# A change to a kernel

A Trainium2 kernel in raw Bass. Each change is traced through the code before it is run; then its result is given, and at the end why.

## The inputs

From the reference program:

~~~python
D_MODEL = 1024
BATCH = 1
SEQ = 256
DEPTH = 1
N_MIXERS = 4
CHUNK = 64
CONV_K = 5
PLE_DIM = 256
GDN_QK_HEADS = 8
GDN_V_HEADS = 16
GDN_HEAD_DIM = 128
GDN_KEY_WIDTH = GDN_QK_HEADS * GDN_HEAD_DIM
GDN_VAL_WIDTH = GDN_V_HEADS * GDN_HEAD_DIM
GDN_CONV_CH = 2 * GDN_KEY_WIDTH + GDN_VAL_WIDTH
GDN_IN = GDN_CONV_CH + GDN_VAL_WIDTH + 4 * GDN_V_HEADS
M2_D_INNER = 2 * D_MODEL
M2_HEAD_DIM = 64
M2_HEADS = M2_D_INNER // M2_HEAD_DIM
M2_GROUPS = 4
M2_HEADS_PER_GROUP = M2_HEADS // M2_GROUPS
M2_STATE = 128
M2_CONV_CH = M2_D_INNER + 2 * M2_GROUPS * M2_STATE
M2_IN = M2_D_INNER + M2_CONV_CH + 2 * M2_HEADS
HG_EXPAND = 128
HG_HEADS = D_MODEL // HG_EXPAND
HG_WIDTH = HG_HEADS * HG_EXPAND
HG_IN = 5 * HG_WIDTH
GLA_HEADS = 4
GLA_KEY_WIDTH = D_MODEL // 2
GLA_VAL_WIDTH = D_MODEL
GLA_K = GLA_KEY_WIDTH // GLA_HEADS
GLA_V = GLA_VAL_WIDTH // GLA_HEADS
GLA_GATE_RANK = 16
GLA_GATE_TEMP = 16.0
GLA_IN = 2 * GLA_KEY_WIDTH + 2 * GLA_VAL_WIDTH + 2 * GLA_GATE_RANK
def setup_inputs(seed=0):
    out = dict(first_inputs(seed))
    for name, value in second_inputs(seed + 1).items():
        if name != "x":
            out[name + "_2"] = value
    return out
def setup_inputs(seed=0):
    import zlib
    import numpy as np
    out = dict(_drawn_inputs(seed))
    spreads = {}
    factors = {'gdn_norm_w': 2.805,
     'moe_b_group': 8.0,
     'moe_b_router': 4.663,
     'e_norm_2': 2.729,
     'e_g_head_2': 4.725,
     'e_s_pool_2': 5.519,
     'o_norm_2': 3.845,
     'o_g_kv_2': 8.0,
     'o_g_q_2': 8.0,
     'o_g_k_2': 8.0}
    for name, (base, spread) in spreads.items():
        noise = np.random.default_rng([zlib.crc32(name.encode()), seed]).standard_normal(out[name].shape)
        drawn = base * np.exp(spread * noise) if base else spread * noise
        out[name] = jnp.asarray(drawn.astype(out[name].dtype))
    for name, factor in factors.items():
        out[name] = (out[name] * factor).astype(out[name].dtype)
    return out
~~~

## The kernel

This version passes the check below. Parts that the changes do not touch are left out, as marked.

~~~python
import numpy as np
import concourse.bass as bass
from concourse import mybir
F32 = mybir.dt.float32
ALU = mybir.AluOpType
ACT = mybir.ActivationFunctionType
AX, AXY = mybir.AxisListType.X, mybir.AxisListType.XY
P = 128
T = 256
NT = T // P
D = 1024
KT = D // P
UC = 256
QKH, VH, HD = 8, 16, 128
# ... lines 15 to 18 left out
AH, AD = 4, 256
POOL_WINDOWS = (2, 4, 8, 16)
CH, CD = 16, 64
IH, IDIM = 4, 64
CAP = 32
GRP = 4
# ... lines 25 to 28 left out
RING = (15, 14, 13, 12, 11, 10, 4, 5, 9, 8, 7, 6, 16, 17, 0, 1, 2, 3, 18, 19)
SEL = 64
BUCKETS, MAXDIST = 32, 128
ALPHA = 2.0 ** 0.25
BIG = 1e30
LEVELS = (1, 2, 4, 8, 16)
# ... lines 35 to 53 stand in the diff
    def __init__(self, sem, base, step):
        self.sem, self.base, self.step, self.n = sem, base, step, 0
    def up(self):
        self.n += self.step
        return self.sem, self.step
# ... lines 59 to 61 left out
    def last(self):
        assert self.base + self.n > 0
        return self.sem, self.base + self.n
class Signals:
    def __init__(self, nc):
        self.nc, self.idle, self.lent = nc, {}, []
    def of(self, engine, name, step=1):
        spare = self.idle.setdefault((engine, step), [])
        sem, base = spare.pop(0) if spare else (self.nc.alloc_semaphore(name), 0)
# ... lines 71 to 79 left out
def constants():
# ... lines 81 to 91 left out
        return np.stack([ordered(before, w) for w in (0, 0, 1, 1)], 1)
# ... lines 93 to 106 left out
    common = {
        "ident": eye, "ones": np.ones((P, P)), "upto_all": i <= j,
        "columns": np.concatenate([np.tile(np.array([1e-6, 1e-5, 0.5 * -np.log(HD), 1.0, -1.0, 64e-6]), (P, 1)),
# ... lines 110 to 123 left out
def const_map(group):
    at, out = 0, {}
# ... lines 126 to 129 left out
class Build:
    def __init__(self, nc, ins, out):
        self.nc, self.ins, self.out = nc, ins, out
        self.signals = Signals(nc)
        self.multiplied = [Signal(nc.alloc_semaphore(f"slot{s}_multiplied"), 0, 1) for s in range(NSLOT)]
        self.arrived = [Signal(nc.alloc_semaphore(f"slot{s}_arrived"), 0, 16) for s in range(NSLOT)]
        self.stored = Signal(nc.alloc_semaphore("output_stored"), 0, 16)
        self.ps = nc.alloc_psum_tensor("ps", [P, 8, 512], F32)
        self.slots = nc.alloc_sbuf_tensor("slots", [P, 6, KT, UC], F32)
# ... lines 139 to 143 left out
        self.xt = nc.alloc_sbuf_tensor("xt", [P, KT, T], F32)
# ... lines 145 to 166 left out
    def bank(self, b, n=512, at=0):
        return self.ps[:, b, at:at + n]
    def four(self, b):
        return self.bank(b).rearrange("p (n j) -> p n j", n=4)
    def two(self, b, n=512):
        return self.bank(b, n).rearrange("p (n t) -> p n t", n=2)
    def col(self, k):
        return self.c["columns"][:, k:k + 1]
    def slot(self, s):
# ... lines 176 to 181 left out
        at = 0 if s == 18 else ARENA - (16 - s) * KT * UC
# ... lines 183 to 185 left out
    def fill(self, slot, unit):
        SP, filled = self.nc.sync, self.arrived[slot].n // 16
        if filled:
            SP.wait_ge(*self.multiplied[slot](filled))
        SP.dma_start(self.slot(slot), self.ins["wu"][unit]).then_inc(*self.arrived[slot].up())
    def project(self, lhs, units, halves, emptied=None, slots=(0, 1, 2, 3), base=0):
        M, groups, done = self.nc.tensor, 4 // halves, []
        for i in range(units // halves):
            cg = i % groups
            if i >= groups:
                M.wait_ge(*emptied(i - groups + 1))
            for h in range(halves):
                s = slots[(i * halves + h) % len(slots)]
                M.wait_ge(*self.arrived[s](self.multiplied[s].n + 1))
                for t in range(NT):
                    for k in range(KT):
                        q = M.matmul(self.bank(base + cg, UC, t * UC), lhs[:, h * KT + k, t * P:(t + 1) * P],
                                     self.slot(s)[:, k, :], start=(t == 0 and k == 0 and h == 0),
                                     stop=(k == KT - 1 and h == halves - 1), skip_group_check=True)
                q.then_inc(*self.multiplied[s].up())
            done.append(self.multiplied[s].last())
        return done
    def turn_tensor(self, src, ktiles, banks, turned, kept):
        M = self.nc.tensor
# ... lines 210 to 218 left out
    def turn_scalar(self, dst, ktiles, banks, turned, kept, scale=None):
        A, n = self.nc.scalar, len(banks)
# ... lines 221 to 229 left out
    def gdn(self):
        al, g, new = self.alloc, Place(), self.signals.of
# ... lines 232 to 265 left out
        g.dm, g.at = (al(n, M8) for n in ("dm", "at"))
# ... lines 267 to 298 left out
        g.gates_f, g.gates_fk = new("PE", "gates_by_feature"), new("DVE", "gates_kept")
# ... lines 300 to 309 left out
        SP, I = self.nc.sync, self.ins
# ... lines 311 to 369 left out
    def gdn_tensor(self, g):
        M, c, bank, ps = self.nc.tensor, self.c, self.bank, self.ps
        ident, hx, hq = c["ident"], g.halves, g.quarters
# ... lines 373 to 687 left out
        for cg in range(3):
# ... lines 689 to 692 left out
        for cg in range(4):
# ... lines 694 to 697 left out
        M, s, t = self.nc.tensor, OUT_SLOTS[0][cg], part // 2
# ... lines 699 to 710 left out
        M, s = self.nc.tensor, OUT_SLOTS[1][cg]
# ... lines 712 to 721 left out
        A, bank, two, col, ps, hx = self.nc.scalar, self.bank, self.two, self.col, self.ps, g.halves
# ... lines 723 to 968 left out
        V, bank, ps, hx, c = self.nc.vector, self.bank, self.ps, g.halves, self.c
# ... lines 970 to 973 left out
        wide = lambda n: self.c[n].unsqueeze(1).to_broadcast([P, 2, 256])
# ... lines 975 to 1214 left out
    def moe(self):
        al, g, new = self.alloc, Place(), self.signals.of
# ... lines 1217 to 1224 left out
        g.e1, g.e2, g.o1, g.o2 = (al(n, [P, NT, EPG]) for n in ("e1", "e2", "o1", "o2"))
# ... lines 1226 to 1244 left out
        g.loaded, g.route_in = new("SP", "moe_inputs_in", 16), new("SP", "route_inputs_in", 16)
# ... lines 1246 to 1250 left out
        g.first_half = new("PE", "first_tile_scattered")
# ... lines 1252 to 1261 left out
        g.spill_in, g.spill_hidden, g.spill_turned, g.spill_downed, g.spill_over, g.spill_silu, g.spill_kept, \
            g.spill_made, g.spill_share, g.spill_x_turned, g.spill_x_kept = (
                Signal(self.nc.alloc_semaphore(n), 0, step) for n, step in (
# ... lines 1265 to 1308 left out
        SP, I = self.nc.sync, self.ins
# ... lines 1310 to 1325 left out
        SP, I = self.nc.sync, self.ins
# ... lines 1327 to 1329 left out
        for cg, s in enumerate(GATE_SLOTS):
            self.fill(s, U_PE + cg)
        SP.wait_ge(*self.multiplied[18](self.arrived[18].n // 16))
        for at, name in ((0, "ln_g"), (1, "ln_b")):
# ... lines 1334 to 1336 left out
        M, bank, c = self.nc.tensor, self.bank, self.c
# ... lines 1338 to 1373 left out
        self.projected = [self.out_done(2), self.out_done(4)] + [
            self.multiplied[OUT_SLOTS[1][cg]].last() for cg in (1, 2, 3)]
# ... lines 1376 to 1392 left out
        M, bank = self.nc.tensor, self.bank
# ... lines 1394 to 1405 left out
    def hidden_tensor(self, g, i):
        M, bank, c, FT = self.nc.tensor, self.bank, self.c, HID // P
        for half in range(2):
            slots = self.step_slots(i, half)
# ... lines 1410 to 1438 left out
    def step_slots(self, i, j):
        slots = [RING[(12 * i + 4 * j + e) % NSLOT] for e in range(GRP)]
# ... lines 1441 to 1443 left out
    def down(self, g, i):
        M, FT = self.nc.tensor, HID // P
        slots = self.step_slots(i, 2)
# ... lines 1447 to 1463 left out
        M = self.nc.tensor
# ... lines 1465 to 1474 left out
        A = self.nc.scalar
# ... lines 1476 to 1504 left out
        A = self.nc.scalar
# ... lines 1506 to 1519 left out
        A = self.nc.scalar
# ... lines 1521 to 1525 left out
        M = self.nc.tensor
# ... lines 1527 to 1533 left out
        A, var = self.nc.scalar, g.stats[:, t, 25:26]
        n = 2 * row + t + 1
        A.wait_ge(*g.var(n))
        A.activation(var, var, ACT.Ln, bias=self.col(1)).then_inc(*g.var_ln.up())
        A.wait_ge(*g.var_ln(n))
        A.activation(var, var, ACT.Exp, scale=-0.5).then_inc(*g.var_exp.up())
    def norm_kept_scalar(self, g, row, t, bank):
        A = self.nc.scalar
        A.wait_ge(*g.route_in(3))
        A.wait_ge(*g.turned(2 * t + 1))
        for k in range(4):
            q = A.activation(self.xt[:, k, t * P:(t + 1) * P], self.bank(bank, P, k * P), ACT.Identity,
                             scale=g.lnf[:, row, 0, k:k + 1], bias=g.lnf[:, row, 1, k:k + 1])
        q.then_inc(*g.xt_kept.up())
    def norm_kept_vector(self, g, row, t, bank):
        V = self.nc.vector
# ... lines 1550 to 1556 left out
        V, st = self.nc.vector, g.stats
# ... lines 1558 to 1563 left out
        V, st, x = self.nc.vector, g.stats, self.x[:, t]
# ... lines 1565 to 1567 left out
        V, x, w, b = self.nc.vector, self.x[:, t], g.rows[:, 0], g.rows[:, 1]
# ... lines 1569 to 1579 left out
    def moe_vector(self, g):
        V, c, bank, m = self.nc.vector, self.c, self.bank, g.m
        NG = GROUPS + EXPERTS
        def v(q):
            q.then_inc(*g.step.up())
            V.wait_ge(*g.step.last())
# ... lines 1586 to 1630 left out
        lg, g1, e1, e2, o1, o2 = g.lg, g.g1, g.e1, g.e2, g.o1, g.o2
# ... lines 1632 to 1687 left out
        V, bank = self.nc.vector, self.bank
# ... lines 1689 to 1706 left out
        V = self.nc.vector
# ... lines 1708 to 1712 left out
        SP = self.nc.sync
# ... lines 1714 to 1722 left out
        M, FT, bank = self.nc.tensor, HID // P, self.bank
# ... lines 1724 to 1756 left out
        A, FT = self.nc.scalar, HID // P
# ... lines 1758 to 1771 left out
        V = self.nc.vector
# ... lines 1773 to 1807 left out
        V = self.nc.vector
# ... lines 1809 to 1825 left out
    def embed(self):
        al, g, new = self.alloc, Place(), self.signals.of
        self.top = 4352
        g.sg = al("sg", [P, 4, NT, UC])
        g.gates = new("ACT", "gates_made")
# ... lines 1831 to 1833 left out
        self.xe = self.yt[:, 0:KT, :]
# ... lines 1835 to 1840 left out
        SP = self.nc.sync
# ... lines 1842 to 1844 left out
        M, n2 = self.nc.tensor, self.norm2
# ... lines 1846 to 1862 left out
        g.projected = [self.multiplied[s].last() for s in GATE_SLOTS]
# ... lines 1864 to 1875 left out
        M = self.nc.tensor
# ... lines 1877 to 1883 left out
        A = self.nc.scalar
# ... lines 1885 to 1899 left out
        for cg in range(3):
# ... lines 1901 to 1911 left out
    def embed_vector(self, g):
        V = self.nc.vector
        for cg in range(4):
            V.wait_ge(*g.embedded_p)
            V.wait_ge(*g.gates(cg + 1))
# ... lines 1917 to 1923 left out
    def even(self):
        al, g, new = self.alloc, Place(), self.signals.of
        self.top = 0
# ... lines 1927 to 1954 stand in the diff
                                    "pooled_kept", "h_squares", "h_ln", "h_exp", "zb_kept", "za_kept"))
        (g.sums_made, g.diag_made, g.raw_made, g.step, g.raw_clear, g.abs_made, g.lf_made, g.tap, g.convolved, g.ab_made, g.top_made, g.den_made,
         g.w_made, g.hn_made, g.zb_made, g.za_made, self.even_added) = (
            new("DVE", n) for n in ("square_sums_made", "diagonal_made", "raw_made", "vector_step", "raw_cleared", "abs_made", "forget_made", "tap_done",
                                    "convolved", "a_spread", "top_made", "denominator_made", "weights_made",
                                    "hn_made", "zb_made", "za_made", "even_added"))
        self.x_turned, self.x_kept, self.x_squared, self.odd_in = (
            new("PE", "odd_raw_x_turned"), new("ACT", "odd_raw_x_kept"), new("ACT", "odd_x_squared"),
            new("SP", "odd_inputs_in", 16))
# ... lines 1964 to 1967 left out
    def even_sync(self, g):
        SP, I = self.nc.sync, self.ins
        SP.wait_ge(*self.embedded(4))
        n = const_map("pool")[1]
        SP.wait_ge(*self.multiplied[4](self.arrived[4].n // 16))
        SP.dma_start(self.slots[:, 4].rearrange("p a b -> p (a b)")[:, 0:n], I["c_pool"]).then_inc(
# ... lines 1974 to 1990 stand in the diff
    def even_tensor(self, g):
        M, c, bank = self.nc.tensor, self.c, self.bank
        g.qk_done = [self.first_unit]
        for i in range(2):
            for s in range(4):
                if (i, s) == (0, 0):
# ... lines 1997 to 2000 left out
                    q.then_inc(*g.r_spread.up())
                    continue
                if i > 0:
                    M.wait_ge(*g.raw_made(s + 1))
                M.wait_ge(*self.arrived[s](self.multiplied[s].n + 1))
                for n in range(2):
                    for k in range(KT):
                        q = M.matmul(bank(s, T, T * n), self.slots[:, s, k, n * P:(n + 1) * P],
# ... lines 2009 to 2034 stand in the diff
                q = M.matmul(bank(6 + h // 2, P, (h % 2) * T + t * P), g.ab[:, t, h], c["ident"],
# ... lines 2036 to 2041 stand in the diff
                         start=(k == 0), stop=(k == 1), skip_group_check=True)
        M.wait_ge(*g.rows_kept(2))
        for h in range(AH):
# ... lines 2045 to 2047 left out
        q.then_inc(*g.scores.up())
# ... lines 2049 to 2052 left out
        M.wait_ge(*g.kept(20))
        for t, s, b in ((0, 0, 0), (1, 0, 1), (1, 1, 2)):
            for h in range(AH):
                q = M.transpose(bank(b, P, h * P), g.ww[t][:, h, s * P:(s + 1) * P], c["ident"])
            q.then_inc(*g.w_turned.up())
        for t in range(NT):
# ... lines 2059 to 2064 left out
            q.then_inc(*g.values.up())
        M.wait_ge(*self.arrived[4](self.multiplied[4].n + 1))
        M.wait_ge(*self.arrived[5](self.multiplied[5].n + 1))
        win = c["window"].rearrange("p (g s t) -> p g s t", g=4, s=NT)
        pw = self.slots[:, 5].rearrange("p a b -> p (a b)").rearrange("p (g f n) -> p g f n", g=4, f=2)
        def pool(i):
# ... lines 2071 to 2080 stand in the diff
            M.wait_ge(*g.p_kept(i + 1))
            if i >= 2:
                M.wait_ge(*g.zb_made(i - 1))
# ... lines 2084 to 2087 left out
            q.then_inc(*(self.multiplied[5] if i == 3 else g.mixed).up())
        def turn_pooled(j):
# ... lines 2090 to 2094 left out
            q.then_inc(*g.zb_turned.up())
# ... lines 2096 to 2131 left out
        for cg in range(2):
# ... lines 2133 to 2135 left out
        for cg in range(2, 4):
# ... lines 2137 to 2141 left out
    def turn_columns(self, c):
        M = self.nc.tensor
        M.wait_ge(*self.even_added(c + 1))
        for j in range(2):
            for t in range(NT):
# ... lines 2147 to 2156 stand in the diff
                    q = M.matmul(self.bank(s, UC, t * UC), self.xe[:, k, t * P:(t + 1) * P],
                                 self.slots[:, s, k, :], start=(t == 0 and k == 0), stop=(k == KT - 1),
                                 skip_group_check=True)
            q.then_inc(*self.multiplied[s].up())
            done.append(self.multiplied[s].last())
        return done
    def even_scalar(self, g):
        A, bank = self.nc.scalar, self.bank
        r = self.rms[:, 8:8 + NT]
        A.wait_ge(*g.sums_made(1))
        A.activation(r, r, ACT.Ln, scale=1.0 / D, bias=self.col(0)).then_inc(*g.st_ln.up())
        A.wait_ge(*g.st_ln(1))
# ... lines 2169 to 2185 stand in the diff
                                 scale=r[:, t:t + 1])
            q.then_inc(*g.kept.up())
        A.wait_ge(*g.a_rows(1))
        for b in range(2):
            A.activation(g.arow[:, 2 * b:2 * b + 2], bank(6 + b).rearrange("p (h s) -> p h s", h=2),
                         ACT.Copy).then_inc(*g.rows_kept.up())
# ... lines 2192 to 2197 left out
        for n in range(4, 20):
            A.wait_ge(*g.projected[n])
# ... lines 2200 to 2202 left out
            for t in range(NT):
                q = A.activation(dst[:, t], bank(i % 4, UC, t * UC), ACT.Silu if i < 8 else ACT.Copy,
                                 scale=r[:, t:t + 1])
            q.then_inc(*g.kept.up())
        for b in range(3):
            A.wait_ge(*g.w_turned(b + 1))
            A.activation(g.wt[:, :, b], bank(b).rearrange("p (h j) -> p h j", h=AH), ACT.Copy).then_inc(
# ... lines 2210 to 2231 left out
        A.activation(g.mm[:, 5], g.mm[:, 5], ACT.Exp, scale=-0.5).then_inc(*g.h_exp.up())
        self.turn_scalar(self.yt[:, 0:8], KT, [4, 5, 6, 7], g.za_turned, g.za_kept, g.fcol(F_HEAD))
        for cg in range(4):
# ... lines 2235 to 2242 left out
    def even_vector(self, g):
        V, c, bank = self.nc.vector, self.c, self.bank
        def v(q):
            q.then_inc(*g.step.up())
            V.wait_ge(*g.step.last())
# ... lines 2248 to 2251 left out
            *g.sums_made.up())
        V.wait_ge(*g.st_exp(1))
        for t in range(NT):
# ... lines 2255 to 2261 stand in the diff
            if i > 0:
                V.wait_ge(*g.convolved(8))
            v(V.tensor_copy(g.cws[:, :, :], g.ecw[:, 8 * i:8 * i + 8, :]))
            for s in range(4):
                V.wait_ge(*g.qk_done[4 * i + s])
                if i > 0:
                    V.wait_ge(*g.convolved(2 * s + 2))
                V.tensor_tensor(g.raw[:, 2 * s:2 * s + 2, 3:3 + T], bank(s).rearrange("p (n t) -> p n t", n=2),
                                g.rrow[:, :].unsqueeze(1).to_broadcast([P, 2, T]), ALU.mult).then_inc(*g.raw_made.up())
                V.wait_ge(*g.raw_made(4 * i + s + 1))
                for tap in range(4):
                    for n in range(2):
                        j = 2 * s + n
                        o, src = g.qk[:, 8 * i + j, :], g.raw[:, j, tap:tap + T]
                        if tap == 0:
                            V.tensor_scalar(o, src, g.cws[:, j, 0:1], None, ALU.mult).then_inc(*g.tap.up())
                        else:
# ... lines 2279 to 2294 stand in the diff
        V.tensor_copy(g.ab[:, :, :, :], g.ai[:, :, :].unsqueeze(3).to_broadcast([P, NT, AH, P])).then_inc(
            *g.ab_made.up())
        V.wait_ge(*g.rows_kept(2))
        mm = g.mm
        for t in range(NT):
# ... lines 2300 to 2305 left out
            V.tensor_tensor(mm[:, 3, t], mm[:, 1, t], g.bc[:, t], ALU.subtract).then_inc(*g.top_made.up())
            V.wait_ge(*g.w_exp(t + 1))
            V.wait_ge(*g.scores(1))
# ... lines 2309 to 2325 left out
        for i in range(4):
            V.wait_ge(*(g.mix_done if i == 3 else g.mixed(i + 1)))
            cols = g.pj[:, 2, :, i * UC:(i + 1) * UC]
            V.tensor_tensor(cols, cols, bank(2 + i % 2).rearrange("p (t n) -> p t n", t=NT), ALU.mult).then_inc(
# ... lines 2330 to 2337 left out
        for i in range(4):
            V.wait_ge(*g.out_done[i])
            cols = self.x[:, :, i * UC:(i + 1) * UC]
            V.tensor_tensor(cols, cols, bank(i).rearrange("p (t n) -> p t n", t=NT), ALU.add).then_inc(
                *self.even_added.up())
    def odd(self):
        al, g, new = self.alloc, Place(), self.signals.of
        self.top = 0
# ... lines 2346 to 2352 stand in the diff
        g.tb = [al(f"tb{t}", [P, CH, (t + 1) * P]) for t in range(NT)]
        g.ck, g.ckt = al("ck", [P, NT, UC]), al("ckt", [P, 2, T])
        g.qit, g.kit, g.wi = al("qit", [P, 2, T]), al("kit", [P, T]), al("wi", [P, NT, IH])
        g.s4, g.rl, g.work, g.best = al("s4", [P, 4]), al("rl", [P, IH, T]), al("work", [P, T]), al("best", [P, 8])
        g.mask, g.sh, g.qn = al("mask", [P, NT, T]), al("sh", [P, NT, CH]), al("qn", [P, NT, CH])
        g.lgs = [al(f"lg{n}", [P, 4, T]) for n in range(2)]
        g.pt = al("weights", [P, 4, NT, P])
        g.mx, g.dn = al("mx", [P, NT, CH]), al("dn", [P, NT, CH])
# ... lines 2361 to 2370 stand in the diff
                                   "expanded", "q_sums", "k_turned", "logits_product", "weights_turned",
                                   "values_product", "out_turned"))
        (g.st_ln, g.st_exp, g.bias_kept, g.index_kept, g.c_kept, g.relu, g.c_sq, g.c_ln, g.c_exp,
# ... lines 2374 to 2391 left out
        for i in range(4):
            cols = slice(i * UC, (i + 1) * UC)
            self.nc.sync.wait_ge(*g.added(i + 1))
            self.nc.sync.dma_start(self.out.rearrange("a (n p) d -> p (a n) d", p=P)[:, :, cols],
                                   self.x[:, :, cols]).then_inc(*self.stored.up())
        self.nc.sync.wait_ge(*self.stored(4))
    def odd_sync(self, g):
        SP, I = self.nc.sync, self.ins
# ... lines 2400 to 2405 left out
        for s in (4, 5):
            self.fill(s, U_UK + s - 4)
        for i in range(2):
            for s in range(4):
# ... lines 2410 to 2418 stand in the diff
            for n in range(2):
                for k in (2 * cg, 2 * cg + 1):
                    q = M.matmul(bank(5, T, n * T), self.slots[:, 5, k, n * P:(n + 1) * P], self.xt[:, k, :],
                                 start=(n == 0 and k == 0), stop=(k == KT - 1), skip_group_check=True)
            if cg == 0:
                self.turn_columns(3)
        q.then_inc(*self.multiplied[5].up())
# ... lines 2426 to 2437 stand in the diff
            q = M.matmul(bank(0, P, t * P), c["ones"], g.diag[:, t], start=True, stop=True, skip_group_check=True)
# ... lines 2439 to 2448 stand in the diff
        for t in range(NT):
            S = (t + 1) * P
            for h in range(IH):
# ... lines 2452 to 2454 left out
            q.then_inc(*g.scores.up())
        g.q_done, g.z_done, g.out_done = [], [], []
        def queries(i):
            M.wait_ge(*self.arrived[i](self.multiplied[i].n + 1))
# ... lines 2459 to 2482 left out
        def gates(part):
            u, t, k0 = part // 4, part % 4 // 2, 4 * (part % 2)
            if part % 4 == 0:
                M.wait_ge(*self.arrived[u](self.multiplied[u].n + 1))
                M.wait_ge(*(g.expand_kept(4), g.expand_kept(4), g.z_kept(2), g.raw_made(1))[u])
            for k in range(k0, k0 + 4):
                q = M.matmul(bank(g.z_banks[u], UC, t * UC), self.xt[:, k, t * P:(t + 1) * P], self.slots[:, u, k, :],
                             start=(t == 0 and k == 0), stop=(k == KT - 1), skip_group_check=True)
            if part % 4 == 3:
                q.then_inc(*self.multiplied[u].up())
                g.z_done.append(self.multiplied[u].last())
# ... lines 2494 to 2519 left out
        def values(n):
# ... lines 2521 to 2603 left out
    def odd_scalar(self, g):
        A, bank = self.nc.scalar, self.bank
        r = self.rms[:, 8:8 + NT]
        A.wait_ge(*g.sums_made(1))
        A.activation(r, r, ACT.Ln, scale=1.0 / D, bias=self.col(0)).then_inc(*g.st_ln.up())
        A.wait_ge(*g.st_ln(1))
        A.activation(r, r, ACT.Exp, scale=-0.5).then_inc(*g.st_exp.up())
        A.wait_ge(*g.bias(1))
# ... lines 2612 to 2624 stand in the diff
            if t > 0:
                A.wait_ge(*g.masked(2 * t - 1))
            for h in range(IH):
                q = A.activation(g.rl[:, h, 0:S], bank(g.pairs[t][h % 2], S, (h // 2) * S), ACT.Relu,
                                 scale=IDIM ** -0.5)
            q.then_inc(*g.relu.up())
        A.wait_ge(*g.c_kept(1))
# ... lines 2632 to 2639 left out
        A.activation(g.s4[:, 0:NT], g.s4[:, 0:NT], ACT.Exp, scale=-0.5).then_inc(*g.c_exp.up())
# ... lines 2641 to 2653 left out
        def keep_gates(u):
            A.wait_ge(*g.z_done[u])
            cols = slice(u * UC, (u + 1) * UC)
# ... lines 2657 to 2701 left out
        A.activation(qn, qn, ACT.Exp, scale=-0.5).then_inc(*g.q_exp.up())
# ... lines 2703 to 2715 left out
    def odd_vector(self, g):
        V, c, bank = self.nc.vector, self.c, self.bank
        def v(q):
            q.then_inc(*g.step.up())
            V.wait_ge(*g.step.last())
# ... lines 2721 to 2728 left out
        V.wait_ge(*g.st_exp(1))
        for t in range(NT):
            q = V.tensor_scalar(g.diag[:, t], c["ident"], r[:, t:t + 1], None, ALU.mult)
        q.then_inc(*g.diag_made.up())
        V.tensor_scalar(g.neg[:, :], r, -1.0, None, ALU.mult)
        V.scalar_tensor_tensor(g.rr[:, :], r, IH ** -0.5, r, ALU.mult, ALU.mult).then_inc(*g.rr_made.up())
        V.wait_ge(*g.index_kept(1))
        V.wait_ge(*g.r_spread(1))
# ... lines 2737 to 2742 stand in the diff
            for h in range(1, IH):
                q = V.scalar_tensor_tensor(mk, g.rl[:, h, 0:S], g.wi[:, t, h:h + 1], mk, ALU.mult, ALU.add)
                if h < IH - 1:
# ... lines 2746 to 2753 left out
            V.tensor_tensor(mk, wk, g.late[:, t, 0:S], ALU.subtract).then_inc(*g.masked.up())
# ... lines 2755 to 2782 left out
        def silu(u):
# ... lines 2784 to 2796 left out
        def gate_first(half):
            cols, heads = half_of(0, half)
# ... lines 2799 to 2801 left out
        def gate_second(half):
            cols, heads = half_of(1, half)
# ... lines 2804 to 2809 left out
        def second_rows(half):
            cols, heads = half_of(1, half)
# ... lines 2812 to 2833 left out
        for i in range(4):
            V.wait_ge(*g.out_done[i])
            cols = self.x[:, :, i * UC:(i + 1) * UC]
# ... lines 2837 to 2850 left out
def layout(I):
    A = {}
# ... lines 2853 to 2860 left out
        heads.append(np.stack([pack_units(q)[0, 0] for q in parts]))
    cols = lambda w: pack_units(w)[0]
    halves = lambda w: pack_units(w).transpose(1, 0, 2, 3, 4).reshape(-1, P, KT, UC)
    wide = lambda w: w.reshape(2, P, D).transpose(1, 0, 2).reshape(P, KT, UC)
# ... lines 2865 to 2869 left out
    g0, e1 = 5 * D, 5 * D + 2 * AH
    o = I["o_w_in_2"][0]
    ck, ki = D, D + 512
    units = np.concatenate([
        np.concatenate(heads), halves(I["gdn_w_out"][0]),
# ... lines 2875 to 2891 stand in the diff
    feat = lambda v: v.reshape(-1, P).T
    A["feat"] = np.concatenate([feat(I["e_norm_2"][0]), feat(I["o_norm_2"][0]), feat(I["e_g_head_2"][0]),
                                feat(I["e_s_pool_2"][0]), feat(I["o_g_kv_2"][0]),
# ... lines 2895 to 2906 left out
    I = {k: np.asarray(v) for k, v in inputs.items()}
    A = layout(I)
    for k in KEEP:
        A[k] = I[k]
# ... lines 2911 to 2920 left out
    A = arrays_of(inputs)
# ... lines 2922 to 2926 left out
~~~

## The check

Each version is built for the chip and then run in the instruction-level simulator with its race detector on. The run must end, and the outputs must be finite and agree with the reference within bounds. A version can fail by a data race, a semaphore race, a deadlock, NaN or inf, wrong values, a read of memory that it has not written, or a refusal by the build. The simulator fills memory that was never written with NaN and refuses most reads of bytes that still belong to an earlier tile.

## Change 1, to the kernel above

~~~diff
--- before.py
+++ after.py
@@ -35,19 +35,19 @@
 NSLOT = 20
 GATE_SLOTS = (15, 14, 13, 12)
 TAKEN = -2.0 ** 126
-ARENA = 27500
+ARENA = 29600
 U_GDN = 0
 U_GOUT = U_GDN + 3 * QKH
 U_MOE = U_GOUT + 8
 U_PE = U_MOE + 3 * EXPERTS
 U_POOL = U_PE + 5
 U_EIN = U_POOL + 1
-U_EOUT = U_EIN + 28
+U_EOUT = U_EIN + 27
 U_OIN = U_EOUT + 8
 U_OOUT = U_OIN + 8
 U_UK = U_OOUT + 4
-U_CKV = U_UK + 2
-UNITS = U_CKV + 2
+U_QI = U_UK + 2
+UNITS = U_QI + 1
 F_ENORM, F_ONORM, F_HEAD, F_POOL, F_KV, F_Q, F_K = 0, 8, 16, 24, 32, 34, 35
 FEATS = 36
 class Signal:
@@ -1927,28 +1927,31 @@
         g.late_at = al("late", [P, const_map("late")[1]])
         self.const_views("late", g.late_at)
         self.const_views("pool", self.slots[:, 4].rearrange("p a b -> p (a b)"))
-        g.ecw, g.wif, g.bif = al("ecw", [P, 16, 4]), al("wif", [P, KT, 2 * AH]), al("bif", [P, 2 * AH])
+        g.ecw, g.bif = al("ecw", [P, 16, 4]), al("bif", [P, 2 * AH])
         g.feat, g.st = al("feat", [P, FEATS]), al("st", [P, 4])
         self.even_feat, self.even_top = g.feat, self.top
-        self.wki, self.rb = al("wki", [P, KT, 132]), al("rb", [BUCKETS, CH])
+        self.wki, self.rb = al("wki", [P, KT, P]), al("rb", [BUCKETS, CH])
+        self.wkc = al("wkc", [P, KT, UC + IH])
         self.top = self.even_top
         g.qk, g.pj = al("qk", [P, 16, T]), al("pj", [P, 5, NT, D])
         g.raw, g.cws = al("raw", [P, 8, T + 3]), al("cws", [P, 8, 4])
         g.gt = al("gt", [P, NT, 2 * AH])
-        g.diag, g.rrow, g.gf = al("diag", [P, NT, P]), al("rrow", [P, T]), al("gf", [P, T])
+        g.diag, g.rrow = al("diag", [P, NT, P]), al("rrow", [P, T])
         g.lf, g.l2, g.bc, g.ai = (al(n, [P, NT, AH]) for n in ("lf", "l2", "bc", "ai"))
         g.ab, g.arow = al("ab", [P, NT, AH, P]), al("arow", [P, AH, T])
         g.ww = (al("w0", [P, AH, P]), al("w1", [P, AH, T]))
         g.wt, g.mm, g.hn = al("wt", [P, AH, 3, P]), al("mm", [P, 8, NT, AH]), al("hn", [P, NT, AH, AD])
         g.pT = al("pooled", [P, 4, T])
+        g.wvg = al("wvg", [P, KT, UC + 2 * AH])
         g.fcol = lambda at: (lambda k: g.feat[:, at + k:at + k + 1])
         g.late = self.c["late"].rearrange("p (t s) -> p t s", t=NT)
         g.loaded = new("SP", "even_inputs_in", 16)
-        (g.r_spread, g.gates_f, g.gates, g.sums, g.a_rows, g.scores, g.w_turned, g.values, g.pooled, g.mixed, g.zb_turned,
+        g.values_in = new("SP", "first_values_weights_in", 16)
+        (g.r_spread, g.values_gates, g.sums, g.a_rows, g.scores, g.w_turned, g.values, g.pooled, g.mixed, g.zb_turned,
          g.za_turned) = (
-            new("PE", n) for n in ("norms_spread", "gates_by_feature", "gates", "gate_sums", "a_rows", "scores", "weights_turned",
+            new("PE", n) for n in ("norms_spread", "values_and_gates", "gate_sums", "a_rows", "scores", "weights_turned",
                                    "values_product", "pooled", "pool_mixed", "zb_turned", "za_turned"))
-        (g.st_ln, g.st_exp, g.rrow_kept, g.gf_kept, g.abs_exp, g.soft_ln, g.silu, g.kept, g.rows_kept, g.m_exp,
+        (g.st_ln, g.st_exp, g.rrow_kept, g.gates_kept, g.abs_exp, g.soft_ln, g.silu, g.kept, g.rows_kept, g.m_exp,
          g.w_exp, g.w_kept, g.o_sig, g.p_kept, g.h_sq, g.h_ln, g.h_exp, g.zb_kept, g.za_kept) = (
             new("ACT", n) for n in ("st_ln", "st_exp", "norms_kept", "gates_kept", "abs_exp", "soft_ln", "qk_silu",
                                     "product_kept", "rows_kept", "m_exp", "w_exp", "weights_kept", "o_sigmoid",
@@ -1974,17 +1977,18 @@
             *self.arrived[4].up())
         SP.dma_start(g.late_at, I["c_late"]).then_inc(*g.loaded.up())
         SP.dma_start(g.ecw[:, :, :], I["ecw"]).then_inc(*g.loaded.up())
-        SP.dma_start(g.wif[:, :, :], I["w_if"]).then_inc(*g.loaded.up())
         SP.dma_start(g.bif[:, :], I["e_b_if_2"].to_broadcast([P, 2 * AH])).then_inc(*g.loaded.up())
         SP.dma_start(g.feat[:, :], I["feat"]).then_inc(*g.loaded.up())
-        for i in range(7):
-            for s in range(4):
-                self.fill(s, U_EIN + 4 + 4 * i + s)
+        for s in range(4):
+            self.fill(s, U_EIN + 4 + s)
+        SP.dma_start(g.wvg[:, :, :], I["w_vg"]).then_inc(*g.values_in.up())
+        for u in range(9, 32):
+            self.fill(u % 4, U_EIN + u - 1)
         SP.wait_ge(*g.scores(1))
         SP.dma_start(self.wki[:, :, :], I["w_ki"]).then_inc(*self.odd_in.up())
         SP.dma_start(self.rb[:, :], I["rel_bias_2"]).then_inc(*self.odd_in.up())
-        for s in (4, 5):
-            self.fill(s, U_CKV + s - 4)
+        self.fill(5, U_QI)
+        SP.dma_start(self.wkc[:, :, :], I["w_kc"]).then_inc(*self.odd_in.up())
         for i, order in enumerate(((1, 3, 0, 2), (1, 0, 3, 2))):
             for s in order:
                 self.fill(s, U_EOUT + 4 + 4 * i + s)
@@ -2009,26 +2013,23 @@
                                      self.xe[:, k, :], start=(k == 0), stop=(k == KT - 1), skip_group_check=True)
                 q.then_inc(*self.multiplied[s].up())
                 g.qk_done.append(self.multiplied[s].last())
-                if (i, s) == (0, 2):
-                    M.wait_ge(*g.loaded(5))
-                    for k in range(KT):
-                        q = M.matmul(self.ps[0:2 * AH, 4, 0:T], g.wif[:, k, :], self.xe[:, k, :], start=(k == 0),
-                                     stop=(k == KT - 1), skip_group_check=True)
-                    q.then_inc(*g.gates_f.up())
-            if i == 0:
-                M.wait_ge(*g.gf_kept(1))
-                for t in range(NT):
-                    q = M.transpose(bank(4, 2 * AH, T + 2 * AH * t), g.gf[0:2 * AH, t * P:(t + 1) * P],
-                                    c["ident"][0:2 * AH, 0:2 * AH])
-                q.then_inc(*g.gates.up())
+        M.wait_ge(*g.raw_made(8))
+        M.wait_ge(*g.values_in(1))
+        M.wait_ge(*g.rrow_kept(1))
+        for t in range(NT):
+            for k in range(KT):
+                q = M.matmul(bank(5 * t, UC + 2 * AH), self.xe[:, k, t * P:(t + 1) * P], g.wvg[:, k, :], start=(k == 0),
+                             stop=(k == KT - 1), skip_group_check=True)
+        q.then_inc(*g.values_gates.up())
+        g.projected = [g.values_gates(1)] + self.project_on(g, 1, 1)
         M.wait_ge(*g.lf_made(1))
-        M.wait_ge(*g.raw_made(8))
         for t in range(NT):
             for s in range(t + 1):
                 q = M.matmul(bank(4, AH, t * AH), c["upto_all"] if s == t else c["ones"], g.lf[:, s, :],
                              start=(s == 0), stop=(s == t), skip_group_check=True)
         q.then_inc(*g.sums.up())
-        g.projected = self.project(self.xe, 4, 1)
+        for n in (2, 3):
+            g.projected += self.project_on(g, n, 1)
         M.wait_ge(*g.ab_made(1))
         for h in range(AH):
             for t in range(NT):
@@ -2036,6 +2037,7 @@
                              start=True, stop=True, skip_group_check=True)
         q.then_inc(*g.a_rows.up())
         M.wait_ge(*g.silu(2))
+        M.wait_ge(*g.kept(1))
         for h in range(AH):
             for k in range(2):
                 M.matmul(bank(4 + h // 2, T, (h % 2) * T), g.qk[:, 2 * h + k, P:2 * P], g.qk[:, 8 + 2 * h + k, :],
@@ -2071,10 +2073,11 @@
             b = i % 2
             if i >= 2:
                 M.wait_ge(*g.p_kept(i - 1))
+            reach = P + POOL_WINDOWS[i]
             for f in range(2):
-                for s in range(NT):
-                    q = M.matmul(bank(b, T, f * T), g.pj[:, 4, s, (2 * i + f) * P:(2 * i + f + 1) * P],
-                                 win[:, i, s], start=(s == 0), stop=(s == NT - 1), skip_group_check=True)
+                for s, (at, n) in enumerate(((0, reach), (P, P))):
+                    q = M.matmul(bank(b, n, f * T + at), g.pj[:, 4, s, (2 * i + f) * P:(2 * i + f + 1) * P],
+                                 win[:, i, s, at:at + n], start=(s == 0), stop=(s == NT - 1), skip_group_check=True)
             q.then_inc(*(self.multiplied[4] if i == 3 else g.pooled).up())
         def mix(i):
             b = i % 2
@@ -2147,10 +2150,11 @@
                 q = M.transpose(self.bank(4 + c, P, j * T + t * P), self.x[:, t, (2 * c + j) * P:(2 * c + j + 1) * P],
                                 self.c["ident"])
         q.then_inc(*self.x_turned.up())
-    def project_on(self, g, n):
+    def project_on(self, g, n, count=4):
         M, done = self.nc.tensor, []
-        for s in range(4):
-            M.wait_ge(*g.kept(n + s - 3))
+        for s in range(n % 4, n % 4 + count):
+            if n > 3:
+                M.wait_ge(*g.kept(n + s - 3))
             M.wait_ge(*self.arrived[s](self.multiplied[s].n + 1))
             for t in range(NT):
                 for k in range(KT):
@@ -2169,17 +2173,23 @@
         A.activation(r, r, ACT.Exp, scale=-0.5).then_inc(*g.st_exp.up())
         A.wait_ge(*g.r_spread(1))
         A.activation(g.rrow[:, :], bank(5, T), ACT.Copy).then_inc(*g.rrow_kept.up())
-        A.wait_ge(*g.gates_f(1))
-        A.activation(g.gf[0:2 * AH, :], self.ps[0:2 * AH, 4, 0:T], ACT.Copy).then_inc(*g.gf_kept.up())
+        for i in range(2):
+            A.wait_ge(*g.convolved(8 * i + 8))
+            o = g.qk[:, 8 * i:8 * i + 8, :]
+            A.activation(o, o, ACT.Silu).then_inc(*g.silu.up())
+        A.wait_ge(*g.projected[0])
+        for t in range(NT):
+            q = A.activation(g.gt[:, t], bank(5 * t, 2 * AH, UC), ACT.Copy, scale=r[:, t:t + 1])
+        q.then_inc(*g.gates_kept.up())
+        for t in range(NT):
+            q = A.activation(g.pj[:, 0, t, 0:UC], bank(5 * t, UC), ACT.Copy, scale=r[:, t:t + 1])
+        q.then_inc(*g.kept.up())
+        A.preload_act_table_set("natural_log_exp_and_others")
         A.wait_ge(*g.abs_made(1))
         A.activation(g.l2[:, :, :], g.l2[:, :, :], ACT.Exp, scale=-1.0).then_inc(*g.abs_exp.up())
         A.wait_ge(*g.abs_exp(1))
         A.activation(g.l2[:, :, :], g.l2[:, :, :], ACT.Ln, bias=1.0).then_inc(*g.soft_ln.up())
-        for i in range(2):
-            A.wait_ge(*g.convolved(8 * i + 8))
-            o = g.qk[:, 8 * i:8 * i + 8, :]
-            A.activation(o, o, ACT.Silu).then_inc(*g.silu.up())
-        for cg in range(4):
+        for cg in range(1, 4):
             A.wait_ge(*g.projected[cg])
             for t in range(NT):
                 q = A.activation(g.pj[:, 0, t, cg * UC:(cg + 1) * UC], bank(cg, UC, t * UC), ACT.Copy,
@@ -2255,7 +2265,7 @@
             q = V.tensor_scalar(g.diag[:, t], c["ident"], r[:, t:t + 1], None, ALU.mult)
         q.then_inc(*g.diag_made.up())
         V.wait_ge(*g.raw_clear(1))
-        V.wait_ge(*g.loaded(5))
+        V.wait_ge(*g.loaded(4))
         V.wait_ge(*g.rrow_kept(1))
         fg = g.gt[:, :, AH:2 * AH]
         for i in range(2):
@@ -2279,16 +2289,11 @@
                             V.wait_ge(*g.tap(24 * i + 6 * s + 2 * (tap - 1) + n + 1))
                             V.scalar_tensor_tensor(o, src, g.cws[:, j, tap:tap + 1], o, ALU.mult, ALU.add).then_inc(
                                 *(g.convolved if tap == 3 else g.tap).up())
-            if i == 0:
-                V.wait_ge(*g.gates(1))
-                for t in range(NT):
-                    q = V.scalar_tensor_tensor(g.gt[:, t], bank(4, 2 * AH, T + 2 * AH * t), r[:, t:t + 1], g.bif[:, :],
-                                               ALU.mult, ALU.add)
-                v(q)
-                V.scalar_tensor_tensor(g.l2[:, :, :], fg, -1.0, fg, ALU.mult, ALU.max).then_inc(*g.abs_made.up())
-                V.wait_ge(*g.soft_ln(1))
-                V.scalar_tensor_tensor(g.lf[:, :, :], fg, 0.0, g.l2[:, :, :], ALU.min, ALU.subtract).then_inc(
-                    *g.lf_made.up())
+        V.wait_ge(*g.gates_kept(1))
+        v(V.tensor_tensor(g.gt[:, :, :], g.gt[:, :, :], g.bif[:, :].unsqueeze(1).to_broadcast([P, NT, 2 * AH]), ALU.add))
+        V.scalar_tensor_tensor(g.l2[:, :, :], fg, -1.0, fg, ALU.mult, ALU.max).then_inc(*g.abs_made.up())
+        V.wait_ge(*g.soft_ln(1))
+        V.scalar_tensor_tensor(g.lf[:, :, :], fg, 0.0, g.l2[:, :, :], ALU.min, ALU.subtract).then_inc(*g.lf_made.up())
         V.wait_ge(*g.sums(1))
         v(V.tensor_copy(g.bc[:, :, :], bank(4, 2 * AH).rearrange("p (t n) -> p t n", t=NT)))
         v(V.tensor_tensor(g.ai[:, :, :], g.gt[:, :, 0:AH], g.bc[:, :, :], ALU.subtract))
@@ -2346,7 +2351,8 @@
         g.late_at = al("late", [P, const_map("late")[1]])
         self.const_views("late", g.late_at)
         self.top, g.feat = self.even_top, self.even_feat
-        g.wki, g.rb = al("wki", [P, KT, 132]), al("rb", [BUCKETS, CH])
+        g.wki, g.rb = al("wki", [P, KT, P]), al("rb", [BUCKETS, CH])
+        g.wkc = al("wkc", [P, KT, UC + IH])
         g.eps, g.neg, g.rr, g.diag = al("eps", [P, 2, NT]), al("neg", [P, NT]), al("rr", [P, NT]), al("diag", [P, NT, P])
         g.pq, g.fb = al("pq", [P, 2, NT, D]), al("fb", [CH, 2 * T])
         g.xn, g.kk, g.vv = (al(n, [P, NT, D]) for n in ("xn", "kk", "vv"))
@@ -2361,10 +2367,12 @@
         g.fcol = lambda at: (lambda k: g.feat[:, at + k:at + k + 1])
         g.late = self.c["late"].rearrange("p (t s) -> p t s", t=NT)
         g.pairs = ((5, 7), (4, 6))
+        g.c_banks = (4, 1)
         g.z_banks = (6, 7, 7, 4)
         g.qT, g.kT = self.yt[:, 0:8], self.yt[:, 8:16]
         g.q_squares = g.xn[:, :, :].rearrange("p t d -> p (t d)").rearrange("p (k t) -> p k t", k=KT)
         g.bias_out, g.bias_in = (new("SP", n, 16) for n in ("bias_rows_stored", "bias_tiles_in"))
+        g.c_done, g.wi_kept = new("PE", "compressed"), new("ACT", "index_weights_kept")
         (g.r_spread, g.bias, g.index, g.scores, g.c_turned, g.expanded, g.q_sums, g.k_turned, g.logits, g.p_turned,
          g.products, g.out_turned) = (
             new("PE", n) for n in ("odd_norms_spread", "bias_rows", "index_product", "index_scores", "c_turned",
@@ -2410,9 +2418,8 @@
                 self.fill(s, U_OIN + 4 + 4 * i + s)
     def odd_tensor(self, g):
         M, c, bank = self.nc.tensor, self.c, self.bank
-        M.wait_ge(*self.arrived[4](self.multiplied[4].n + 1))
         M.wait_ge(*self.arrived[5](self.multiplied[5].n + 1))
-        M.wait_ge(*self.odd_in(2))
+        M.wait_ge(*self.odd_in(3))
         M.wait_ge(*self.x_kept(2))
         for cg in range(4):
             M.wait_ge(*self.x_kept(cg + 1))
@@ -2426,12 +2433,8 @@
         M.matmul(self.ps[0:CH, 7, :], g.rb[:, :], c["onehot"][0:BUCKETS, :], start=True, stop=True).then_inc(
             *g.bias.up())
         for k in range(KT):
-            M.matmul(bank(6, T), g.wki[:, k, 0:P], self.xt[:, k, :], start=(k == 0), stop=(k == KT - 1),
-                     skip_group_check=True)
-        for t in range(NT):
-            for k in range(KT):
-                q = M.matmul(bank(6, IH, T + t * IH), self.xt[:, k, t * P:(t + 1) * P], g.wki[:, k, P:P + IH],
-                             start=(k == 0), stop=(k == KT - 1), skip_group_check=True)
+            q = M.matmul(bank(6, T), g.wki[:, k, :], self.xt[:, k, :], start=(k == 0), stop=(k == KT - 1),
+                         skip_group_check=True)
         q.then_inc(*g.index.up())
         M.wait_ge(*g.diag_made(1))
         for t in range(NT):
@@ -2439,10 +2442,9 @@
         q.then_inc(*g.r_spread.up())
         for t in range(NT):
             for k in range(KT):
-                q = M.matmul(bank(4, UC, t * UC), self.xt[:, k, t * P:(t + 1) * P], self.slots[:, 4, k, :],
+                q = M.matmul(bank(g.c_banks[t], UC + IH), self.xt[:, k, t * P:(t + 1) * P], g.wkc[:, k, :],
                              start=(k == 0), stop=(k == KT - 1), skip_group_check=True)
-        q.then_inc(*self.multiplied[4].up())
-        g.c_done = self.multiplied[4].last()
+            q.then_inc(*g.c_done.up())
         M.wait_ge(*g.kit_made(1))
         M.wait_ge(*g.c_kept(1))
         M.wait_ge(*g.bias_kept(1))
@@ -2612,13 +2614,14 @@
         A.activation(g.fb[:, :], self.ps[0:CH, 7, :], ACT.Copy).then_inc(*g.bias_kept.up())
         A.wait_ge(*g.index(1))
         A.activation(g.qit[:, :, :], self.two(5), ACT.Copy)
-        A.activation(g.kit[:, :], bank(6, T), ACT.Copy)
+        A.activation(g.kit[:, :], bank(6, T), ACT.Copy).then_inc(*g.index_kept.up())
         A.wait_ge(*g.rr_made(1))
         for t in range(NT):
-            q = A.activation(g.wi[:, t], bank(6, IH, T + t * IH), ACT.Copy, scale=g.rr[:, t:t + 1])
-        q.then_inc(*g.index_kept.up())
-        A.wait_ge(*g.c_done)
-        A.activation(g.ck[:, :, :], self.two(4), ACT.Copy).then_inc(*g.c_kept.up())
+            A.wait_ge(*g.c_done(t + 1))
+            A.activation(g.wi[:, t], bank(g.c_banks[t], IH, UC), ACT.Copy, scale=g.rr[:, t:t + 1]).then_inc(
+                *g.wi_kept.up())
+            q = A.activation(g.ck[:, t], bank(g.c_banks[t], UC), ACT.Copy)
+        q.then_inc(*g.c_kept.up())
         for t in range(NT):
             S = (t + 1) * P
             A.wait_ge(*g.scores(t + 1))
@@ -2737,6 +2740,7 @@
         V.tensor_tensor(g.kit[:, :], g.kit[:, :], bank(0, T), ALU.mult).then_inc(*g.kit_made.up())
         for t in range(NT):
             S = (t + 1) * P
+            V.wait_ge(*g.wi_kept(t + 1))
             V.wait_ge(*g.relu(t + 1))
             wk, mk = g.work[:, 0:S], g.mask[:, t, 0:S]
             v(V.tensor_scalar(mk, g.rl[:, 0, 0:S], g.wi[:, t, 0:1], None, ALU.mult))
@@ -2875,17 +2879,18 @@
         np.concatenate([wgu, wdn], 1).reshape(3 * EXPERTS, P, KT, UC),
         cols(I["pe_w_gate"][0]), wide(I["pe_w_proj"][0])[None],
         I["e_w_pool_2"][0].reshape(4, 2, P, 256).transpose(2, 0, 1, 3).reshape(1, P, KT, UC),
-        cols(e[:, :3 * D]), cols(e[:, 4 * D:g0]), cols(e[:, e1 + D:]), cols(e[:, 3 * D:4 * D]), cols(e[:, e1:e1 + D]),
+        cols(e[:, :2 * D]), cols(e[:, 2 * D + UC:3 * D]), cols(e[:, 4 * D:g0]), cols(e[:, e1 + D:]), cols(e[:, 3 * D:4 * D]), cols(e[:, e1:e1 + D]),
         halves(I["e_w_out_2"][0]),
         cols(o[:, :D]), cols(o[:, ki + 68:]), cols(I["o_w_out_2"][0]),
-        wide(I["o_w_uk_2"][0])[None], wide(I["o_w_uv_2"][0])[None], cols(o[:, ck:ki])])
+        wide(I["o_w_uk_2"][0])[None], wide(I["o_w_uv_2"][0])[None], cols(o[:, ck + UC:ki])])
     assert len(units) == UNITS
     A["wu"] = units
     ktile = lambda w: w.reshape(KT, P, -1).transpose(1, 0, 2)
     A["w_route"] = ktile(np.concatenate([I["moe_w_group"][0], I["moe_w_router"][0]], 1))
     A["b_route"] = np.concatenate([I["moe_b_group"], I["moe_b_router"]], 1)
-    A["w_if"] = ktile(e[:, g0:e1])
-    A["w_ki"] = ktile(np.concatenate([o[:, ki:ki + 64], o[:, ki:ki + 68]], 1))
+    A["w_vg"] = ktile(np.concatenate([e[:, 2 * D:2 * D + UC], e[:, g0:e1]], 1))
+    A["w_ki"] = ktile(np.concatenate([o[:, ki:ki + 64], o[:, ki:ki + 64]], 1))
+    A["w_kc"] = ktile(np.concatenate([o[:, ck:ck + UC], o[:, ki + 64:ki + 68]], 1))
     A["lnf"] = np.stack([I[n][0].reshape(2, KT, P).transpose(2, 0, 1) for n in ("ln_g", "ln_b")], 2)
     A["pt"] = I["p"][0, 0].T.reshape(2, P, T).transpose(1, 0, 2)
     A["ecw"] = I["e_conv_2"][0].reshape(4, 16, P).transpose(2, 1, 0)
~~~

### Trace

1. Hunks in order.
 - Constants: ARENA 27500 to 29600, U_EOUT = U_EIN+27, and U_CKV (2 units) becomes U_QI (1 unit).
 - `even`: wif and gf go, wvg and wkc come, wki shrinks to 128 columns, and signals are renamed.
 - `even_sync`: four `loaded` DMAs instead of five, a w_vg DMA on `values_in`, refills u = 9..31, slot 4's refill dropped, w_kc added to `odd_in`.
 - `even_tensor`: the gate matmuls and transposes in bank 4 go. Value block 0 and the gates share one product in banks 0 and 5, then `project_on` with count 1.
 - Pooling: narrower column ranges. `project_on`: a count, and a wait only for n > 3.
 - `even_scalar`, `even_vector`: the gate chain moves after both convolutions.
 - `odd`, with its engines: c and index weights come from wkc into banks 4 and 1, with `c_done` and `wi_kept` as signals. `layout`: matching arrays.

2. Unit numbering. `cols(e[:, :2 * D])` gives 8 units, `2 * D + UC:3 * D` gives 3, `4 * D:g0` gives 4, and the remaining three blocks must give 12, as the old 28 = 12+4+12. So 27 matches U_EOUT. Refill u=9 goes to slot 1 with unit 8, which is value block 1. u=12 goes to slot 0 with unit 11, the first unit of `4 * D:g0`. u=31 goes to slot 3 with unit 30 = U_EOUT+3. Old u=31 was unit 31 = 28+3, the same weight. Slot 0 loses one fill and one product, and `fill` and the tensor side both count relatively.

3. Arena space in the even phase, in floats after even_top: qk 4096, pj 10240, raw 2072, cws 32, gt 16, diag and rrow 512, four small ones 32, ab and arow 2048, w0/w1 1536, wt 1536, mm 64, hn 2048, pT 1024, wvg 2112. That is 27368. Even_top is 112 plus the late constants, whose length is left out. Against the old version the part after even_top grows by 1856 and even_top loses wif's 64, net 1792, while ARENA grows by 2100, so the margin widens by 308. Odd grows by 2048 in wki and wkc and loses 64 with even_top, also under 2100. Whether 8400 more bytes per partition fit SBUF cannot be formed; other allocations are unseen.

4. Overlay of wkc. `self.top = self.even_top` puts wki (1024), rb (16) and wkc (2080) over the first 3120 floats of qk's 4096. Could the DMA overwrite live qk? SP passes `SP.wait_ge(*g.scores(1))` first, and scores increments after the last qk operand shown. Odd repeats the allocations in the same order, so the addresses agree. Reuse of qk as scratch after scores would sit in omitted lines (2210 to 2231 for instance) and stays open.

5. Who fills wvg? `SP.dma_start(g.wvg[:, :, :], I["w_vg"])` follows `embedded(4)`, so the gate slots that lie in the same high arena have been consumed. Shape: ktile of 256+8 columns is [128, 8, 264]. PE waits `values_in(1)`, its only DMA. `loaded`: late, ecw, bif, feat make 4, and the vector engine waits loaded(4), a full count. No printed line still asks for 5.

6. The new product. `bank(5 * t, UC + 2 * AH)` is 264 columns of banks 0 and 5, under 512, and each bank has its own start. Bank 0 last held the slot-0 product, read by the raw multiply; `raw_made(8)` covers it. Bank 5 held the spread norms; `rrow_kept(1)` covers it. `project_on(g, 1, 1)` runs s=1 into bank 1, with no kept wait as n=1, also after raw_made(8). Its t=1 columns have start False, and the first start cleared the bank's bits, so they overwrite.

7. Does this order deadlock? PE: values_gates, block 1, wait lf_made. ACT: convolved(8), Silu, convolved(16), Silu, projected[0], gates_kept, kept(1), then abs_made. DVE: both convolution rounds need loaded(4), rrow_kept(1), qk_done and its own counts, then gates_kept, abs_made, soft_ln, lf_made. PE then writes the sums into bank 4; DVE makes ab; PE meanwhile does blocks 2 and 3. SP reaches wvg after the slot-3 refill, which needs only the i=0 products. The chain is acyclic.

8. Gate arithmetic. `bank(5 * t, 2 * AH, UC)` reads columns 256..263, scaled by r per token; then bif is added, `max(-f, f)`, exp(-|f|), ln(1+·), min(f,0) minus that. It is the same formula as before without the transposes. The bias add is closed by `v(...)` before the next read. ACT reads r as a scale only after `r_spread(1)`, which depends on st_exp through diag_made. The preload call changes no tensor; Copy is in every set, as the Trainium skill's page on activation LUTs says of cheap filler functions. The call's own legality is not printed.

9. Bank reuse afterwards. `project_on(g, 4)` with s=0 waits kept(1); s=3 waits kept(4), the old indices. Scores writes banks 4 and 5; the added `M.wait_ge(*g.kept(1))` follows both ACT reads of bank 5 on a FIFO engine. Bank 4's sums were read before ab_made, which PE waited for.

10. Pooling, i=0: reach 130. s=0 writes columns 0..129 with start, s=1 writes 128..255 without. Columns 128,129 have bits set and add; 130..255 have bits cleared by that start and overwrite, as the PSUM page of the Trainium skill states per column. f=1's start clears bits of a finished group, not its data. i=3: reach 144. If the window is causal, source tokens 0..127 reach output 127+15=142, below 144, and tokens from 128 reach only outputs from 128. The matrix lines are omitted, yet the window sizes fit this reading.

11. Odd inputs. Slot 5 gets U_QI = `o[:, ck + UC:ki]`, formerly the second CKV unit, and PE uses slot 5 for exactly this. Slot 4's fill and product vanish together, and `fill(4, U_UK)` then waits for the pool's last multiplied[4]. `odd_in` has three DMAs, and PE waits odd_in(3), the full count.

12. Odd banks. wkc's product is 260 columns into bank 4, then bank 1. Bank 4 held turned columns, kept by x_kept(1). Bank 1 held even's output, and `turn_columns(3)` had PE wait even_added(4). ACT waits c_done(1), reads columns 256..259 into wi and 0..255 into ck while PE writes bank 1, a different bank. Scores at t=1 uses banks 4 and 6 only after c_kept(1) and kit_made(1).

13. Odd waits. `index_kept` now rides on the kit copy, after the qit copy on the same FIFO engine. DVE issues rr_made before waiting index_kept, and ACT waits rr_made after signalling index_kept, so no cycle arises. DVE reads wi only after the new `V.wait_ge(*g.wi_kept(t + 1))`, one increment per t. The last wait ahead of PE's c product is for diag_made, issued earlier on DVE.

14. No printed fault was found. The riskiest new access is the shared use of bank 5 by value block 0 and then scores, closed by `M.wait_ge(*g.kept(1))`. What remains is the unseen SBUF total, unseen scratch use of qk and the unseen window matrix. The forecast is that the version passes.

Verdict before the run: it passes the check (chance of passing: 82 in 100).

### Result

The version passed the check. It also gave the right result on a Trainium2 chip.

## Why change 1 passed

A near version deadlocked:

~~~text
DeadlockException: Deadlock detected!
simulate(): machine quiescent with 6 timeline(s) still parked — deadlock:
  The program has branches, so an instruction said to be still to come may never run.
  Core 0: PE is stuck at I-11522 (EventSemaphore, just before kernel.py:2547): slot0_arrived (Sem120) is 384 and must be >= 400. Everything found on this core that adds to it has run; SP I-11079 (DMACopy, kernel.py:190) is the last in program order.
[cut]
~~~

From that version to this one:

~~~diff
--- before.py
+++ after.py
@@ -1983,5 +1983,5 @@
             self.fill(s, U_EIN + 4 + s)
         SP.dma_start(g.wvg[:, :, :], I["w_vg"]).then_inc(*g.values_in.up())
-        for u in range(9, 28):
+        for u in range(9, 32):
             self.fill(u % 4, U_EIN + u - 1)
         SP.wait_ge(*g.scores(1))
~~~

The near version broke the count of slot refills. Value block 0 now arrives through `wvg`, so slots 0 to 3 need 4 + 23 = 27 refills in `even_sync` ahead of `SP.wait_ge(*g.scores(1))`, where the old `range(7)` loop made 28. `for u in range(9, 32):` supplies the 23. It starts with unit 8 in slot 1 (value block 1) and ends with u = 28..31, units 27..30, which are `U_EOUT` to `U_EOUT+3`, one in each slot.

The near version had `range(9, 28)`: 19 refills, so each of the four slots was one short. Nothing stops at once, because both sides count relatively: `fill` goes by `self.arrived[slot].n`, the tensor side by `self.multiplied[s].n + 1`. The next fill of a slot satisfies the starved wait with the wrong unit, and the shortage travels to the end. The message shows it there: PE waits for `slot0_arrived` at 400, the 25th arrival, while 384 is 24 arrivals and everything that adds has run, SP I-11079 last. The missing one is slot 0's u = 28.

The rule comes from the code: each slot needs as many fills as products wait on it, in the same unit order. The message confirms it for slot 0; for slots 1 to 3 the count follows from the diff. The passing version also ran correctly on the chip.

The trace in hindsight. The forecast was right. Step 2 decided it: it followed the refills from u=9 to u=31, gave the last unit as 30 = `U_EOUT+3`, and noted that slot 0 loses one fill and one product. It did not write out the fill total for every slot. Step 10 rested on the left-out window matrix. Step 3 left the SBUF total and step 4 the reuse of qk as scratch open; the pass shows that the build found the space and that the simulator saw no conflict there, and the chip's result was right. Step 14 named bank 5 as the riskiest access.

To carry over. When a change takes one weight block out of a ring of slots that is counted relatively, count fills against products for each slot and match the first and last unit; a missing fill can show only at the very end, as a wait one increment short.
